# A change to a kernel

A Trainium2 kernel in raw Bass. Each change is traced through the code before it is run; then its result is given, and at the end why.

## The inputs

From the reference program:

~~~python
D_MODEL = 1024
BATCH = 1
SEQ = 512
DEPTH = 2
D_MIX = D_MODEL
D_SGU = D_MIX // 2
SGU_GROUPS = 4
SGU_GROUP_DIM = D_SGU // SGU_GROUPS
CHUNK = 128
D_ATTN = D_MIX - D_SGU
N_HEADS = 4
HEAD_DIM = D_ATTN // N_HEADS // 2
V_HEAD_DIM = 2 * HEAD_DIM
ROT_DIM = HEAD_DIM // 4
ROPE_THETA = 500000.0
Q_BLOCK = 128
D_FF = 2816
CONV_WIDTH = 3
EPS = 1e-6
D_IN = 2 * D_SGU + 3 * D_ATTN
_first_inputs = first_inputs
_narrow_inputs = first_inputs
DEPTH_2 = 1
D_RNN = D_MODEL // 2
RNN_BLOCKS = 8
RNN_BLOCK = D_RNN // RNN_BLOCKS
CONV_WIDTH_2 = 4
LRU_C = 8.0
N_HEADS_2 = 8
HEAD_DIM_2 = 64
N_KV = 2
REP = N_HEADS_2 // N_KV
D_ATT = N_HEADS_2 * HEAD_DIM_2
CMP_LEN = 32
CMP_STRIDE = 16
CMP_HIDDEN = 256
SLC_BLOCK = 64
SLC_TOPK = 16
WINDOW = 512
Q_BLOCK_2 = 64
D_FF_2 = 4 * D_MODEL
NEG = -1e30
FORCED = 1e4
_drawn_inputs = setup_inputs
def setup_inputs(seed=0):
    out = dict(first_inputs(seed))
    for name, value in second_inputs(seed + 1).items():
        if name != "x":
            out[name + "_2"] = value
    return out
def setup_inputs(seed=0):
    import zlib
    import numpy as np
    out = dict(_drawn_inputs(seed))
    spreads = {}
    factors = {'ada_b_2': 4.934,
     'conv_b_2': 7.848,
     'lru_ba_2': 64.0,
     'lru_bx_2': 24.291,
     'cmp_pos_k_2': 8.0,
     'cmp_pos_v_2': 3.628,
     'norm_rnn_out_2': 4.921,
     'norm_att_out_2': 4.714,
     'post_norm_mix_2': 3.405,
     'pre_norm_mlp_2': 3.27,
     'post_norm_mlp_2': 3.619}
    for name, (base, spread) in spreads.items():
        noise = np.random.default_rng([zlib.crc32(name.encode()), seed]).standard_normal(out[name].shape)
        drawn = base * np.exp(spread * noise) if base else spread * noise
        out[name] = __import__('jax').numpy.asarray(drawn.astype(out[name].dtype))
    for name, factor in factors.items():
        out[name] = (out[name] * factor).astype(out[name].dtype)
    return out
~~~

## The kernel

This version passes the check below. Parts that the changes do not touch are left out, as marked.

~~~python
from contextlib import ExitStack
import numpy as np
import concourse.bass as bass
from concourse import mybir
F32 = mybir.dt.float32
F32R = mybir.dt.float32r
I32 = mybir.dt.int32
ALU = mybir.AluOpType
ACT = mybir.ActivationFunctionType
AX = mybir.AxisListType
P = 128
S = 512
NT = S // P
D = 1024
DT = D // P
DEPTH = 2
HALF = D // 2
HT = HALF // P
HEADS = 4
FF = 2816
# ... lines 21 to 26 stand in the diff
CMP_LEN, CMP_STRIDE = 32, 16
NCMP = (S - CMP_LEN) // CMP_STRIDE + 1
ROT = 16
THETA = 500000.0
LRU_C = 8.0
TAPS2 = 4
LOOK = 3
# ... lines 34 to 48 left out
FT = 2 * FF // P
# ... lines 50 to 55 left out
PI_BELOW = 3.1415925
def constants():
    ident = np.eye(P, dtype=np.float32)
    half = ROT // 2
# ... lines 60 to 83 left out
C_QSCALE = C_SLOPE + HEADS2
NCONST = C_QSCALE + HEADS2 // 2
class Stripe:
    def __init__(self, kind, quarters, g0):
        self.kind, self.quarters, self.g0 = kind, quarters, g0
# ... lines 89 to 94 left out
def plan():
    order, g = {}, 0
    def add(name, kind, quarters):
        nonlocal g
        order[name] = Stripe(kind, quarters, g)
        order[name].index = len(order) - 1
        g += quarters
    for l in range(DEPTH):
        for name, kind in (("vs", "T"), ("u", "F"), ("va", "T")):
# ... lines 104 to 112 left out
        add(("down", l, FG - 1), "D2", 4)
    add(("x_rnn",), "F", 4)
    add(("kvs",), "F", 4)
    add(("cmp", 0), "C", 4)
    add(("kw",), "W", 3)
    add(("cmp", 1), "C", 4)
    add(("g_rnn",), "F", 4)
    add(("q2",), "F", 4)
    add(("out2r",), "H", 4)
# ... lines 122 to 128 stand in the diff
    first = order["kvs",].g0
    for i, (name, q) in enumerate(MIXED):
        order[mixed[name]].at[q] = first + i
    assert len(MIXED) == order["q2",].g0 - first
    return order
def raw_quarter(kind, raw, q):
    if kind == "F":
        return raw[:, :].rearrange("p (k c) -> p k c", k=DT)[:, :, q * P:(q + 1) * P]
    if kind == "Q":
        c = (q % 2) * 256 + (q // 2) * P
        return raw[:, :].rearrange("p (k c) -> p k c", k=DT)[:, :, c:c + P]
    if kind == "W":
        w = (P, P, 24)[q]
        return raw[:, 0:DT * 280].rearrange("p (k c) -> p k c", k=DT)[:, :, q * P:q * P + w]
    if kind in ("T", "C"):
        return raw[:, q * 1024:(q + 1) * 1024]
    if kind == "U":
        v = raw[:, :].rearrange("p (h k c) -> p h k c", h=2, k=DT)
        return v[:, q % 2, :, (q // 2) * P:(q // 2 + 1) * P]
    if kind == "H":
        v = raw[:, :].rearrange("p (k c) -> p k c", k=4)
# ... lines 150 to 155 stand in the diff
    if kind == "W":
        w = (P, P, 24)[q]
        return part[:, slot, 0:DT * w].rearrange("p (k c) -> p k c", k=DT)
    if kind in ("T", "C"):
# ... lines 160 to 165 stand in the diff
    def __init__(self):
        self.n, self.f, self.use = [0] * 8, [0] * 8, {}
    def take(self, key, bank, quarter=None, counted=True):
        self.use[key] = (bank, self.n[bank], self.f[bank], quarter)
        self.n[bank] += 1
        if quarter is None and counted:
# ... lines 172 to 191 left out
    def add(tile, steps):
        k = 0
        for n, count in steps:
            beside[n] = (tile, k, count)
            k += count
        assert k == (DT if tile[0] == "q2" else HT)
        ready[n + 1] = tile
# ... lines 199 to 325 left out
    for half in range(2):
# ... lines 327 to 335 left out
    for half in range(2):
        b.take(("pg2_row", half), half)
    b.ffn2 = list(b.n)
# ... lines 339 to 342 left out
def norm_plan():
    out, sq, adds, sums = {}, 0, 0, 0
    def add(e, k):
        nonlocal sq, adds, sums
        out[e] = (len(out), sq, k, adds, sums)
        sums += HEADS if e[0] == "sub" else 1
        sq += k
        if e not in RING:
            adds += k - sums_of(e)
# ... lines 352 to 374 left out
def build(nc, a):
    STR = plan()
    BK = bank_plan(STR)
    NRM = norm_plan()
    SPL = split_plan()
    stripes = list(STR.values())
    by_quarter = sorted(((st, q) for st in stripes for q in range(st.quarters)), key=lambda x: x[0].at[x[1]])
    with ExitStack() as ctx:
        def sb(name, shape, dt=F32, where=ctx):
            return where.enter_context(nc.sbuf_tensor(name, shape, dt))
        def sem(name):
            return ctx.enter_context(nc.semaphore(name))
        rt = sb("rt", [P, HEADS * NT])
        rstd = sb("rstd", [P, HEADS * NT + 1])
        ms = sb("ms", [P, 2 * NT])
        cpar = sb("cpar", [P, 17])
        small = sb("small", [P, 48])
        fgw = sb("fgw", [P, DT, 2])
        sb("to_tiles", [P, 88])
# ... lines 394 to 400 stand in the diff
        n_lo = sb("n_lo", [P, DT, S], F32R)
        zb = sb("zb", [P, 4096])
        zc = sb("zc", [P, 2048])
        with ExitStack() as part:
            za = sb("za", [P, 4096], F32, part)
        x_hi = sb("x_hi", [P, 4, S], F32R)
        x_lo = sb("x_lo", [P, 4, S], F32R)
        zy = sb("zy", [P, 4096])
        with ExitStack() as part:
# ... lines 410 to 428 stand in the diff
        free = [sem(f"free{i}") for i in range(8)]
        landed = [sem(f"landed{i}") for i in range(2)]
        whi_ready, wlo_ready = sem("whi_ready"), sem("wlo_ready")
        quarter_done = sem("quarter_done")
# ... lines 433 to 449 left out
        val_ready, hi_ready, lo_ready = sem("val_ready"), sem("hi_ready"), sem("lo_ready")
# ... lines 451 to 465 left out
        turn_out = sem("turn_out")
        tile6_done = sem("tile6_done")
        y_squared, y_eps, y_root, y_gained = sem("y_squared"), sem("y_eps"), sem("y_root"), sem("y_gained")
# ... lines 469 to 474 stand in the diff
                e.wait_ge(full[b], f + 1)
            else:
                e.wait_ge(quarter_done, quarter + 1)
            return ps[b]
        def emptied(e, key):
            b, n = BK[key][:2]
            e.wait_ge(free[b], n + 1)
        def freed(key):
            return free[BK[key][0]]
        def tiles(buf, k=4):
            return buf.rearrange("p (t s) -> p t s", t=k)
# ... lines 486 to 545 left out
        rb = [zc[:, i * 512:(i + 1) * 512] for i in range(4)]
# ... lines 547 to 559 left out
        def landed_value(st):
            return 32 * (st.index // 2 + 1)
# ... lines 562 to 570 left out
        def _(sp):
            def room(name):
                i = STR[name].index
                if i >= 2:
                    old = stripes[i - 2]
                    sp.wait_ge(whi_ready, old.end())
                    sp.wait_ge(wlo_ready, old.end())
                return i % 2
# ... lines 579 to 581 left out
            def load_f(name, w):
                slot = room(name)
# ... lines 584 to 586 left out
            def load_qk(l, i):
                slot = room(("qk", l, i))
# ... lines 589 to 591 left out
            def load_out(name, l, k0):
                slot = room((name, l))
# ... lines 594 to 644 left out
            for name, (at, k) in ROWS0.items():
                if name != "attn_norm":
                    sp.dma_start(rows[0][at:at + k, :], row_view(name)).then_inc(gains_in, 16)
            for l in range(DEPTH):
# ... lines 649 to 658 left out
                sp.wait_ge(lo_ready, SPL["sub", l] + HEADS)
# ... lines 660 to 663 left out
                for first, end in ((2, DT + 1), (DT + 1, FG)):
                    with sp.Fori(first, end) as j:
                        sp.wait_ge(whi_ready, g0 - 4 + (j - 2) * 8)
                        sp.wait_ge(wlo_ready, g0 - 4 + (j - 2) * 8)
                        load_up(STR["up", l, 2].index % 2, l, j)
                        sp.wait_ge(whi_ready, g0 + (j - 2) * 8)
                        sp.wait_ge(wlo_ready, g0 + (j - 2) * 8)
                        load_down(STR["down", l, 1].index % 2, l, j - 1)
                        if first == 2:
                            sp.wait_ge(ada_used, DT * l + j - 1)
# ... lines 674 to 676 left out
            def load_cmp(j, name):
                slot = room(("cmp", j))
# ... lines 679 to 688 left out
            for name, k0 in (("out2r", 0), ("out2", HT)):
                slot = room((name,))
                r = raw[slot][:, :].rearrange("p (k c) -> p k c", k=HT)
                v = a["w_out_2"][0][k0 * P:(k0 + HT) * P, :].rearrange("(k p) c -> p k c", p=P)
                two(slot, [(r[:, 2 * i:2 * i + 2], v[:, 2 * i:2 * i + 2]) for i in range(2)])
            def load_ff1(slot, j):
                r = raw[slot][:, :].rearrange("p (k c) -> p k c", k=DT)
                v = a["w_ff1_2"][0].rearrange("(k p) c -> p k c", p=P)
                two(slot, [(r[:, 4 * i:4 * i + 4], v[:, 4 * i:4 * i + 4, bass.ds(j * 512, 512)]) for i in range(2)])
            def load_ff2(slot, j):
                r = raw[slot][:, :].rearrange("p (k c) -> p k c", k=4)
                two(slot, [(r[:, 2 * i:2 * i + 2],
                            a["w_ff2_2"][0][bass.ds(j * 512 + i * 256, 256), :].rearrange("(k p) c -> p k c", p=P))
                           for i in range(2)])
# ... lines 703 to 716 stand in the diff
                    sp.wait_ge(out_set, 2 * t + j + 1)
                    sp.dma_start(a["out"][0, t * P:(t + 1) * P, j * S:(j + 1) * S], out_rows[:, t, j * S:(j + 1) * S])\
                        .then_inc(y_sent, 16)
            sp.wait_ge(y_sent, 16 * 2 * NT)
        @block.gpsimd
        def _(pool):
            pool.memset(ones[:, :], 1.0).then_inc(ones_set, 1)
            pool.memset(eps, EPS).then_inc(ones_set, 1)
            pool.memset(zero1, 0.0).then_inc(ones_set, 1)
            pool.memset(fgw[:, :, :], 1.0).then_inc(ones_set, 1)
# ... lines 727 to 737 stand in the diff
                for i in range(pieces[0], min(pieces[-1] + 1, LO_PARTS if st.kind == "H" else count)):
                    if st.kind == "H":
                        c = (i // 2, slice(i % 2 * 256, i % 2 * 256 + 256))
                        part = [v[:, c[0], c[1]] for v in parts]
                    else:
                        c = slice(i * n // count, (i + 1) * n // count)
                        part = [v[:, c] for v in parts]
                    last = pool.tensor_tensor(part[0], part[1], part[2], ALU.subtract)
                if pieces[-1] == LO_PARTS - 1:
                    last.then_inc(wlo_ready, 1)
# ... lines 748 to 751 left out
            def gains_and_weights():
                g = STR["ff1", 0].g0
                for half in range(2):
                    emptied(pool, ("pg1_row", half))
                row_gains(0, 3)
                lo(g, g + 1, g - 3, range(0, 2))
                row_gains(3, 5)
                lo(g, g + 1, g - 3, range(2, 4))
                row_gains(5, 6)
                lo(g + 1, g + 2, g - 2, range(0, 2))
                row_gains(6, 8)
# ... lines 763 to 774 stand in the diff
                                           pattern=[[0, DEPTH * 4], [-1, P]], channel_multiplier=1)\
                            .then_inc(sgu_masked, 1)
                with pool.Fori(0, groups - 1) as j:
                    for g in range(first, first + 8):
# ... lines 779 to 785 stand in the diff
        @block.scalar
        def _(act):
            act.dma_start(const[:, 0:P], a["consts"][:, 0:P]).then_inc(ident_in, 16)
            act.dma_start(rows[0][0:DEPTH * DT, :], row_view("attn_norm")).then_inc(gain_in, 16)
            ahead = [0]
            def hi(g, landed_at, used):
# ... lines 792 to 802 stand in the diff
                    first = [first_in[g], 16] if g < 2 else [landed[0], 32]
                    hi(g, first if g < 3 else landed_value(by_quarter[g][0]), g - 3 if g >= 4 else None)
                ahead[0] = max(ahead[0], min(upto, len(by_quarter)))
            def square(e, i, src, ready, scale=1.0):
# ... lines 807 to 818 left out
                act.activation(dst, src, ACT.Square, scale=scale).then_inc(sq_ready, 1)
            def ring_square(e, f, src, ready):
# ... lines 821 to 823 left out
                act.activation(ring[f % 4], src, ACT.Square).then_inc(sq_ready, 1)
# ... lines 825 to 827 left out
            def root(e, width):
# ... lines 829 to 834 left out
                act.activation(rt[:, 0:n], ps[b][:, 0:n], ACT.Sqrt, bias=eps, scale=1.0 / width)\
                    .then_inc(free[b], 1)
            def split_hi(k, src, dst):
                act.wait_ge(val_ready, k + 1)
                act.activation(dst, src, ACT.Copy).then_inc(hi_ready, 1)
            def split_tiles(name, count, at, shift=None):
                for f in range(count):
# ... lines 842 to 844 left out
                    else:
                        act.wait_ge(val_ready, k + 1)
                        act.activation(n_hi[:, at + f, :], tb[:, k % 3, :], ACT.Identity, bias=shift(f))\
                            .then_inc(hi_ready, 1)
            def raw_hi(e, f, ready):
                act.wait_ge(*ready)
                act.activation(n_hi[:, f, :], h[:, f, :], ACT.Copy, scale=raw_gain(e, f)).then_inc(rawhi_ready, 1)
            act.wait_ge(ones_set, 4)
            def tables():
                emptied(act, "cols0_rest")
                act.wait_ge(ang_ready, 1)
                act.activation(sinT, zc[:, 1024:1536], ACT.Sin).then_inc(rope_ready, 1)
                act.activation(cosT, zc[:, 1536:2048], ACT.Sin).then_inc(rope_ready, 1)
# ... lines 858 to 862 left out
            for l in range(DEPTH):
# ... lines 864 to 978 left out
                gq = STR["up", l, 1].g0
# ... lines 980 to 1005 left out
                g_up = STR["up", l, 0].g0
                up_steps(0, True, lambda i: ensure(g_up + min(i, 3) + 1 + LOOK))
                assert ahead[0] == gq + LOOK
                with act.Fori(1, FG - 1) as j:
                    def run_ahead(i):
                        g = gq + i + LOOK
                        hi(g, landed_value(by_quarter[g][0]) + 32 * (j - 1), g - 3 + 8 * (j - 1))
# ... lines 1013 to 1250 left out
            for f in range(DT):
# ... lines 1252 to 1254 left out
                act.activation(n_hi[:, f, :], b[:, :], ACT.Identity, bias=shift, scale=gain).then_inc(hi_ready, 1)
                act.wait_ge(lo_ready, k - 2)
                act.activation(tb[:, k % 3, :], b[:, :], ACT.Identity, bias=shift, scale=gain).then_inc(val_ready, 1)
                if f in (1, 3):
# ... lines 1259 to 1299 stand in the diff
                if half:
                    act.wait_ge(y_eps, 1 + t + 1)
                    act.wait_ge(y_squared, 2 * NT + i + 1)
                    act.activation(rt[:, t:t + 1], ysum[:, 1, t:t + 1], ACT.Sqrt, bias=ms[:, t:t + 1])\
                        .then_inc(y_root, 1)
        @block.vector
        def _(dve):
            chain = [0]
            def link(ins):
                chain[0] += 1
                ins.then_inc(dve_seq, 1)
                dve.wait_ge(dve_seq, chain[0])
            def add_square(e, i):
# ... lines 1313 to 1321 left out
                dve.tensor_tensor(ss[:, c, :], ss[:, c, :], sq[:, n % 2, :], ALU.add).then_inc(sq_used, 1)
# ... lines 1323 to 1326 left out
            def rstd_read(e):
                b = BK["rstd", e][0]
                dve.tensor_copy(rstd[:, HEADS * NT:HEADS * NT + 1], ps[b][:, S - 1:S]).then_inc(free[b], 1)
            def split_lo(k, src, hi_, lo_):
                dve.wait_ge(hi_ready, k + 1)
                dve.tensor_tensor(lo_, src, hi_, ALU.subtract).then_inc(lo_ready, 1)
            def raw_lo(e, f):
                dve.wait_ge(rawhi_ready, RAW[e] + f + 1)
                dve.scalar_tensor_tensor(n_lo[:, f, :], h[:, f, :], raw_gain(e, f), n_hi.bitcast(F32)[:, f, :],
                                         ALU.mult, ALU.subtract).then_inc(rawlo_ready, 1)
# ... lines 1337 to 1339 left out
            def norm_split(e, name, count, src, gain, at, shift=None):
                factors = norm_rstd(e) if e != ("mix2",) else filled(dve, ("rstd", e))[:, :]
                def lo_(f):
                    k = SPL[name] + f
                    hi_ = n_hi.bitcast(F32)[:, at + f, :]
                    if shift is None:
                        split_lo(k, tb[:, k % 3, :], hi_, n_lo[:, at + f, :])
                    else:
                        dve.wait_ge(hi_ready, k + 1)
                        dve.scalar_tensor_tensor(n_lo[:, at + f, :], tb[:, k % 3, :], shift(f), hi_,
                                                 ALU.add, ALU.subtract).then_inc(lo_ready, 1)
                for f in range(count):
                    k = SPL[name] + f
                    t = tb[:, k % 3, :]
                    if k >= 3:
                        dve.wait_ge(lo_ready, k - 2)
# ... lines 1356 to 1379 left out
            def angles():
                dve.wait_ge(lam_in, 16 * 8)
                for i in range(2):
                    ins = dve.tensor_tensor(lamp[:, 2 * i:2 * i + 2, :], lamv[:, 4 * i:4 * i + 2, :],
# ... lines 1384 to 1393 left out
                for i in range(2):
# ... lines 1395 to 1401 left out
                    ins = dve.tensor_scalar(r, r, -PI_BELOW, None, ALU.max)
# ... lines 1403 to 1414 left out
            def conv_parameters():
                for l in range(DEPTH):
                    pv_ = par[:, l, :].rearrange("p (g j h c) -> p g j h c", g=FG, j=2, h=2)
                    for c in range(4):
                        src = cols[:, 2 + 2 * l + c // 2, FT * (c % 2):FT * (c % 2) + FT]\
# ... lines 1420 to 1458 left out
            for l in range(DEPTH):
# ... lines 1460 to 1551 left out
                            dve.tensor_tensor_reduce(scores[n % 2][:, m, 0:w], filled(dve, ("S", l, n, m))[:, 0:w],
                                                     causal[:, S - w:S], 1.0, LOWEST, ALU.add, ALU.max,
                                                     mxs[:, c:c + 1]).then_inc(freed(("S", l, n, m)), 1)
# ... lines 1555 to 1665 left out
                def ada_step(k):
                    dve.wait_ge(ada_in, 16 * (DT * l + 1) + 16 * k)
                    if isinstance(k, int):
                        dve.wait_ge(c_ready, 1)
                        ins = dve.tensor_scalar(ada_sum, ada_w, csilu[:, k:k + 1], None, ALU.mult)
                    else:
                        dve.wait_ge(ada_used, DT * l + k)
                        ins = dve.scalar_tensor_tensor(ada_sum, ada_w, cpar[:, 16:17], ada_sum, ALU.mult, ALU.add)
# ... lines 1674 to 1715 left out
            for t in range(HT):
                dve.wait_ge(xr_begun, t + 1)
                b = filled(dve, ("x_rnn", t))
                for back in (1, 2, 3):
                    ins = dve.scalar_tensor_tensor(xc[:, t, back:S], b[:, 0:S - back],
# ... lines 1721 to 1842 left out
            def new_rows(t, halves=(0, 1)):
# ... lines 1844 to 1846 left out
                for half in halves:
# ... lines 1848 to 1851 left out
                    part = out_rows[:, t, half * S:half * S + S]
# ... lines 1853 to 1885 left out
            for f in range(DT):
                k = SPL["mlp",] + f
                dve.wait_ge(val_ready, k + 1)
# ... lines 1889 to 1892 left out
            gq = STR["ff1", 1].g0
            def square_steps(j):
                for t in range(4):
                    dve.wait_ge(free[t], n0[t] + j + 1)
                    dve.tensor_tensor(rb[t], rb[t], rb[t], ALU.mult).then_inc(val_ready, 1)
            def ff2_steps(quarter, j, tiles_=range(2 * NT)):
                for i in tiles_:
                    half, t = i // NT, i % NT
                    if t < NT - 1:
                        dve.wait_ge(row_tile_done, 6 * j + 3 * half + t + 1)
                    else:
                        dve.wait_ge(quarter_done, quarter + 2 * half + 2)
                    dve.tensor_tensor(y_token[t][half], y_token[t][half], ps[4 + t][:, :], ALU.add)\
                        .then_inc(free[4 + t], 1)
# ... lines 1907 to 1923 stand in the diff
                dve.tensor_tensor(y_token[t][half], y_token[t][half], ps[4 + i % 4][:, :], ALU.add)\
                    .then_inc(free[4 + i % 4], 1)
            def last_eps(t):
                dve.wait_ge(y_squared, 2 * NT + LAST.index((t, 0)) + 1)
                dve.tensor_scalar(ms[:, t:t + 1], ysum[:, 0, t:t + 1], EPS, None, ALU.add).then_inc(y_eps, 1)
            def last_rows(t):
                dve.wait_ge(y_root, NT + t + 1)
                link(dve.reciprocal(rstd[:, t:t + 1], rt[:, t:t + 1]))
                for half in range(2):
                    dve.wait_ge(y_gained, 2 * NT + LAST.index((t, half)) + 1)
                    part = out_rows[:, t, half * S:half * S + S]
# ... lines 1935 to 1953 left out
        def _(pe):
            def bank(key):
                b, n = BK[key][:2]
                if n:
                    pe.wait_ge(free[b], n)
                return ps[b]
            def quarter(g):
                pe.wait_ge(whi_ready, g + 1)
                pe.wait_ge(wlo_ready, g + 1)
                return w_hi[:, g % 4, :], w_lo[:, g % 4, :]
            def product(out, l_hi, l_lo, r_hi, r_lo, start, stop):
                pe.matmul(out, l_hi, r_hi, start=start, stop=False)
                pe.matmul(out, l_hi, r_lo, start=False, stop=False)
                return pe.matmul(out, l_lo, r_hi, start=False, stop=stop)
# ... lines 1968 to 2008 left out
            def features(keys, g0, split=None, beside=None):
                first = 0
                if split is not None:
                    first = 2
                    parts = [quarter(g0), quarter(g0 + 1)]
                    outs = [bank(keys[0]), bank(keys[1])]
                    for k in range(DT):
                        pe.wait_ge(lo_ready, split + k + 1)
                        for t in range(2):
                            wh, wl = parts[t]
# ... lines 2019 to 2024 left out
                for t in range(first, len(keys)):
                    wh, wl = quarter(g0 + t)
# ... lines 2027 to 2031 left out
            def tokens(keys, g0, raw=None, beside=None):
                outs = [ps[BK[key][0]] for key in keys]
                for q in range(4):
                    wh, wl = quarter(g0 + q)
# ... lines 2036 to 2049 left out
            def narrow(key, g, width):
                wh, wl = quarter(g)
# ... lines 2052 to 2056 left out
            def narrow_rows(name):
                src = turned_in[name]
# ... lines 2059 to 2101 left out
            for l in range(DEPTH):
# ... lines 2103 to 2119 left out
                def project(t, j, halves=(0, 1)):
                    g = STR["qk", l, 0].g0 + 2 * t + j
                    wh, wl = quarter(g)
# ... lines 2123 to 2152 left out
                def out_tile(name, m, x_h, x_l, ks=range(HT)):
                    wh, wl = quarter(STR[name, l].g0 + m // 2)
# ... lines 2155 to 2347 left out
            def block_products(j, first, end):
# ... lines 2349 to 2352 left out
                for q in range(first, end):
                    wh, wl = quarter(STR["cmp", j].at[q])
# ... lines 2355 to 2400 left out
            def query_products(t, first, count):
                wh, wl = quarter(STR["q2",].g0 + t)
# ... lines 2403 to 2410 left out
            def row_products(name, key, half, t, first, count):
# ... lines 2412 to 2414 left out
                for k in range(first, first + count):
                    wh, wl = quarter(STR[name,].g0 + 2 * half + k // 2)
# ... lines 2417 to 2530 left out
            for k in range(HT):
                pe.wait_ge(lo_ready, SPL["att",] + k + 1)
# ... lines 2533 to 2560 left out
            gq = STR["ff1", 1].g0
            def down_rows(g, j, turn):
                pe.wait_ge(lo_ready, SPL["act2",] + 4 * j + 4)
                for half in range(2):
                    for t in range(NT):
                        pe.wait_ge(free[4 + t], n0[4 + t] + 2 * j + half)
                        for k in range(4):
                            q = 2 * half + k // 2
                            if t == 0 and k % 2 == 0:
                                pe.wait_ge(whi_ready, g + q + 1 + turn)
                                pe.wait_ge(wlo_ready, g + q + 1 + turn)
                            wh, wl = w_hi[:, (g + q) % 4, :], w_lo[:, (g + q) % 4, :]
                            c = k % 2 * S
                            last = product(ps[4 + t][:, :], x_hi[:, k, t * P:(t + 1) * P], x_lo[:, k, t * P:(t + 1) * P],
                                           wh[:, c:c + S], wl[:, c:c + S], k == 0, k == 3)
                        if t == NT - 1:
                            last.then_inc(quarter_done, 2)
# ... lines 2578 to 2594 stand in the diff
                last.then_inc(row_tile_done, 1)
_INS = ["x", "positions", "attn_norm", "w_in", "sgu_v_norm", "sgu_w_spatial", "sgu_b_spatial", "lambda_q1",
        "lambda_k1", "lambda_q2", "lambda_k2", "subln_gain", "w_out", "ffn_norm", "w_up", "conv_w", "conv_b",
        "w_down", "final_norm", "c_2", "ada_w_2", "ada_b_2", "pre_norm_mix_2", "w_in_2", "conv_w_2", "conv_b_2",
# ... lines 2599 to 2614 left out
~~~

## The check

Each version is built for the chip and then run in the instruction-level simulator with its race detector on. The run must end, and the outputs must be finite and agree with the reference within bounds. A version can fail by a data race, a semaphore race, a deadlock, NaN or inf, wrong values, a read of memory that it has not written, or a refusal by the build. The simulator fills memory that was never written with NaN and refuses most reads of bytes that still belong to an earlier tile. The race detector takes semaphore waits and drains, with what follows from them, as order. Queue order serves between TensorE's matmuls and transposes, except in the row-tile case below; on another engine it does not order a compute instruction's write after an earlier compute instruction's read, whatever the distance. It also counts as data races, when nothing orders them, two engines on one PSUM bank and 32-partition quadrant, reads included; two matmuls from different row tiles of one tiling mode into one bank and quadrant; and two Pool instructions in which different Q7 cores both read or both write the same 16 partitions, the cores being counted from each operand's start partition. A wait on an engine's compute instruction covers its earlier compute instructions. Most reads of SBUF or PSUM bytes last written under another tensor's name are refused, padding included.

## Change 1, to the kernel above

~~~diff
--- before.py
+++ after.py
@@ -21,6 +21,7 @@
 FG = FF // 256
 FF2 = 4096
 FG2 = FF2 // 512
+SEVEN_FROM = 2
 EPS = 1e-6
 NEG = -1e30
 HEADS2 = 8
@@ -122,7 +123,7 @@
     add(("out2",), "H", 4)
     add(("ff1", 0), "F", 4)
     for j in range(1, FG2):
-        add(("ff1", j), "F", 4)
+        add(("ff1", j), "F" if j < SEVEN_FROM else "S", 4 if j < SEVEN_FROM else 7)
         add(("ff2", j - 1), "H", 4)
     add(("ff2", FG2 - 1), "H", 4)
     mixed = {"kvs": ("kvs",), "cmp0": ("cmp", 0), "kw": ("kw",), "cmp1": ("cmp", 1), "g_rnn": ("g_rnn",)}
@@ -150,6 +151,11 @@
         return v[:, 2 * (q % 2):2 * (q % 2) + 2, (q // 2) * S:(q // 2 + 1) * S]
     k = int(kind[1])
     return raw[:, 0:k * D].rearrange("p (k c) -> p k c", k=k)[:, :, q * 256:(q + 1) * 256]
+SUM_AT = (None, 1, None, 0, 2, None, None)
+SUM_DONE = (None, 2, 3, 1, 4, None, None)
+def weight_block(raw, k_half, m_half):
+    v = raw[:, :].rearrange("p (k c) -> p k c", k=DT)
+    return v[:, 4 * k_half:4 * k_half + 4, 256 * m_half:256 * m_half + 256]
 def split_quarter(kind, part, slot, q):
     if kind in ("F", "U", "Q"):
         return part[:, slot, :].rearrange("p (k c) -> p k c", k=DT)
@@ -160,6 +166,8 @@
         return part[:, slot, :]
     if kind == "H":
         return part[:, slot, :].rearrange("p (k c) -> p k c", k=2)
+    if kind == "S":
+        return part[:, slot, :].rearrange("p (k c) -> p k c", k=4)
     k = int(kind[1])
     return part[:, slot, 0:k * 256].rearrange("p (k c) -> p k c", k=k)
 class Banks:
@@ -394,7 +402,10 @@
         raw = [sb(f"raw{i}", [P, 4096]) for i in range(2)]
         w_hi = sb("w_hi", [P, 4, 1024], F32R)
         w_lo = sb("w_lo", [P, 4, 1024], F32R)
-        h = sb("h", [P, DT, S])
+        with ExitStack() as part:
+            h = sb("h", [P, DT, S], F32, part)
+        sb("first_of_h", [P, 6 * S])
+        t_h = sb("t_h", [P, 2 * S], F32R)
         with ExitStack() as part:
             n_f32 = sb("n_f32", [P, 2, DT, S], F32, part)
         n_hi = sb("n_hi", [P, DT, S], F32R)
@@ -410,19 +421,29 @@
             tb = sb("tb", [P, 3, S], F32, part)
         cb_hi = sb("cb_hi", [P, 16, 64], F32R)
         sb("rest_of_tb", [P, S])
-        sq = sb("sq", [P, 2, S])
-        ss = sb("ss", [P, 2, S])
+        with ExitStack() as part:
+            sq = sb("sq", [P, 2, S], F32, part)
+            ss = sb("ss", [P, 2, S], F32, part)
+        t_sq = sb("t_sq", [P, 2 * S], F32R)
+        t_ss = sb("t_ss", [P, 2 * S], F32R)
         blkw = sb("blkw", [P, 2, HT, P])
         with ExitStack() as part:
             rotF = sb("rotF", [P, 2, S], F32, part)
         cb_lo = sb("cb_lo", [P, 16, 64], F32R)
-        zd = sb("zd", [P, 3328])
+        with ExitStack() as part:
+            zd = sb("zd", [P, 3328], F32, part)
+        t_zd = sb("t_zd", [P, 3, 2 * S], F32R)
+        sb("rest_of_zd", [P, 256])
         cw2 = [sb(f"cw2_{i}", [P, 2, P]) for i in range(2)]
         ones = sb("ones", [P, P])
         cols = sb("cols", [P, 6, P])
         par = sb("par", [P, DEPTH, FG * 16])
         more = sb("more", [P, 144])
-        const = sb("const", [P, NCONST])
+        with ExitStack() as part:
+            const = sb("const", [P, NCONST], F32, part)
+        sb("first_of_const", [P, 2 * P])
+        t_const = sb("t_const", [P, 2 * S], F32R)
+        sb("rest_of_const", [P, NCONST - 2 * P - 2 * S])
         banks = ctx.enter_context(nc.psum_tensor("ps", [P, 8 * S], F32))
         ps = [banks[:, i * S:(i + 1) * S] for i in range(8)]
         full = [sem(f"full{i}") for i in range(8)]
@@ -469,6 +490,32 @@
         rows_set, h_squared, h_eps, h_root = sem("rows_set"), sem("h_squared"), sem("h_eps"), sem("h_root")
         diag_ready = sem("diag_ready")
         row_tile_done = sem("row_tile_done")
+        t_value, t_hi, t_split = sem("t_value"), sem("t_hi"), sem("t_split")
+        w_sums, last_lo, mixed = sem("w_sums"), sem("last_lo"), sem("mixed")
+        wsum = [h[:, 2 * i:2 * i + 2, :].rearrange("p a b -> p (a b)").rearrange("p (k c) -> p k c", k=4)
+                for i in range(4)]
+        def source(st, q):
+            raw_ = raw[st.index % 2]
+            if st.kind != "S":
+                return raw_quarter(st.kind, raw_, q)
+            if SUM_AT[q] is not None:
+                return wsum[SUM_AT[q]]
+            return weight_block(raw_, *((0, 0), None, (0, 1), None, None, (1, 1), (1, 0))[q])
+        def four(buf):
+            return buf.rearrange("p (k c) -> p k c", k=4)
+        t_parts = [t_zd[:, 0, :], t_zd[:, 1, :], t_zd[:, 2, :], t_const[:, :],
+                   cb_lo[:, :, :].rearrange("p a b -> p (a b)"), t_h[:, :], t_sq[:, :], t_ss[:, :]]
+        t_his, t_los = [four(v) for v in t_parts[0:4]], [four(v) for v in t_parts[4:8]]
+        T1, T2, T3, T4 = 0, 2, 1, 3
+        def half_of(buf, k_half, n_half):
+            return buf[:, 4 * k_half:4 * k_half + 4, 256 * n_half:256 * n_half + 256]
+        def c_block(m_half, n_half):
+            return tiles(zc[:, :])[:, 2 * m_half:2 * m_half + 2, 256 * n_half:256 * n_half + 256]
+        SEVEN_BANK = (0, 1, 2, 3, 0, 1, 2)
+        def seven_free(j, i):
+            b = SEVEN_BANK[i]
+            uses = SEVEN_BANK.count(b)
+            return free[b], BK.ffn2[b] + SEVEN_FROM + (j - SEVEN_FROM) * uses + SEVEN_BANK[:i].count(b)
         def filled(e, key):
             b, _, f, quarter = BK[key]
             if quarter is None:
@@ -703,14 +750,9 @@
             load_ff1(room(("ff1", 0)), 0)
             load_ff1(room(("ff1", 1)), 1)
             load_ff2(room(("ff2", 0)), 0)
-            g0 = STR["ff1", 2].g0
-            with sp.Fori(2, FG2) as j:
-                sp.wait_ge(whi_ready, g0 - 4 + (j - 2) * 8)
-                sp.wait_ge(wlo_ready, g0 - 4 + (j - 2) * 8)
-                load_ff1(STR["ff1", 2].index % 2, j)
-                sp.wait_ge(whi_ready, g0 + (j - 2) * 8)
-                sp.wait_ge(wlo_ready, g0 + (j - 2) * 8)
-                load_ff2(STR["ff2", 1].index % 2, j - 1)
+            for j in range(2, FG2):
+                load_ff1(room(("ff1", j)), j)
+                load_ff2(room(("ff2", j - 1)), j - 1)
             load_ff2(room(("ff2", FG2 - 1)), FG2 - 1)
             for t in range(NT):
                 for j in range(2):
@@ -727,11 +769,15 @@
             pool.memset(blkw[:, :, :, :], 0.0).then_inc(blk_zero, 1)
             def lo(g, value, used, pieces=range(LO_PARTS)):
                 st, q = by_quarter[g]
+                if st.kind == "S" and q == 6:
+                    pool.wait_ge(last_lo, (st.index - STR["ff1", SEVEN_FROM].index) // 2 + 1)
+                    pool.memset(small[:, 42:43], 0.0).then_inc(wlo_ready, 1)
+                    return
                 if pieces[0] == 0:
                     if used is not None:
                         pool.wait_ge(quarter_done, used)
                     pool.wait_ge(whi_ready, value)
-                parts = (split_quarter(st.kind, w_lo, g % 4, q), raw_quarter(st.kind, raw[st.index % 2], q),
+                parts = (split_quarter(st.kind, w_lo, g % 4, q), source(st, q),
                          split_quarter(st.kind, w_hi.bitcast(F32), g % 4, q))
                 n = parts[0].shape[1]
                 count = min(n, LO_PARTS)
@@ -763,12 +809,9 @@
                 pool.wait_ge(rows_set, 2 * NT)
                 lo(g + 1, g + 2, g - 2, range(2, 4))
             done = 0
-            for first, groups in [(STR["up", l, 1].g0, FG) for l in range(DEPTH)] + [(STR["ff1", 1].g0, FG2)]:
+            for first, groups in [(STR["up", l, 1].g0, FG) for l in range(DEPTH)]:
                 for g in range(done, first):
-                    if g == STR["ff1", 0].g0:
-                        gains_and_weights()
-                    if g - STR["ff1", 0].g0 not in (0, 1):
-                        lo(g, g + 1, g - 3 if g >= 4 else None)
+                    lo(g, g + 1, g - 3 if g >= 4 else None)
                     if g == 3:
                         pool.wait_ge(sguw_in, 16)
                         pool.affine_select(out=sguw, in_=sguw, compare_op=ALU.is_ge, fill=0.0, base=0,
@@ -779,7 +822,10 @@
                         lo(g, g + 1 + j * 8, g - 3 + j * 8)
                 done = first + 8 * (groups - 1)
             for g in range(done, len(by_quarter)):
-                lo(g, g + 1, g - 3)
+                if g == STR["ff1", 0].g0:
+                    gains_and_weights()
+                if g - STR["ff1", 0].g0 not in (0, 1):
+                    lo(g, g + 1, g - 3)
             for i, (t, half) in enumerate(LAST):
                 pool.wait_ge(*last_added(i))
                 pool.tensor_tensor(y_gain[t][half], y_token[t][half], pg2_row[half], ALU.mult).then_inc(y_gained, 1)
@@ -792,11 +838,13 @@
                 st, q = by_quarter[g]
                 if isinstance(landed_at, list):
                     act.wait_ge(*landed_at)
+                elif st.kind == "S" and SUM_DONE[q] is not None:
+                    act.wait_ge(w_sums, 4 * ((st.index - STR["ff1", SEVEN_FROM].index) // 2) + SUM_DONE[q])
                 elif q == 0:
                     act.wait_ge(landed[st.index % 2], landed_at)
                 if used is not None:
                     act.wait_ge(quarter_done, used)
-                act.activation(split_quarter(st.kind, w_hi, g % 4, q), raw_quarter(st.kind, raw[st.index % 2], q),
+                act.activation(split_quarter(st.kind, w_hi, g % 4, q), source(st, q),
                                ACT.Copy).then_inc(whi_ready, 1)
             def ensure(upto):
                 for g in range(ahead[0], min(upto, len(by_quarter))):
@@ -1259,41 +1307,52 @@
                     ensure(STR["ff1", 0].g0 + 3 + f // 2)
             n0 = BK.ffn2
             gq = STR["ff1", 1].g0
-            def ff1_steps(j, first, run_ahead, last=False):
-                if not first:
-                    act.wait_ge(lo_ready, SPL["act2",] + 4 * j)
+            def hidden_hi(j, hi_=x_hi):
                 for t in range(4):
-                    run_ahead(t)
-                    act.wait_ge(quarter_done, STR["ff1", 0].g0 + t + 1 if first else gq + t + 1 + 8 * (j - 1))
+                    split_hi(SPL["act2",] + 4 * j + t, rb[t], hi_[:, t, :])
+            def ff1_relu(j):
+                g = STR["ff1", j].g0
+                act.wait_ge(lo_ready, SPL["act2",] + 4 * j)
+                for t in range(4):
+                    ensure(g + t + 1 + LOOK)
+                    act.wait_ge(quarter_done, g + t + 1)
                     act.activation(rb[t], ps[t][:, :], ACT.Relu).then_inc(free[t], 1)
-                if last:
-                    run_ahead(4)
-                    run_ahead(5)
-                    act.wait_ge(quarter_done, gq + 4 + 8 * (j - 1))
-                    for t in range(4):
-                        split_hi(SPL["act2",] + 4 * j + t, rb[t], n_hi[:, t, :])
-                    run_ahead(6)
-                    run_ahead(7)
-                    return
-                for i in range(4, 8):
-                    run_ahead(i)
-                if not first:
-                    act.wait_ge(quarter_done, gq + 8 * j)
-                for t in range(4):
-                    split_hi(SPL["act2",] + 4 * j + t, rb[t], x_hi[:, t, :])
-            g_up = STR["ff1", 0].g0
-            ff1_steps(0, True, lambda i: ensure(g_up + min(i, 3) + 1 + LOOK))
-            assert ahead[0] == gq + LOOK
-            with act.Fori(1, FG2 - 1) as j:
-                def run_ahead(i):
-                    g = gq + i + LOOK
-                    hi(g, landed_value(by_quarter[g][0]) + 32 * (j - 1), g - 3 + 8 * (j - 1))
-                ff1_steps(j, False, run_ahead)
-            ahead[0] = gq + 8 * (FG2 - 2) + LOOK
-            ff1_steps(FG2 - 1, False, lambda i: ensure(gq + 8 * (FG2 - 2) + i + 1 + LOOK), last=True)
-            assert ahead[0] == min(gq + 8 * (FG2 - 1) + LOOK, len(by_quarter))
+            def part_hi(n, i, src):
+                act.wait_ge(t_value, n)
+                act.activation(t_his[i], src, ACT.Copy).then_inc(t_hi, 1)
+            ff1_relu(0)
+            hidden_hi(0)
+            ff1_relu(1)
+            part_hi(1, T1, wsum[2])
+            part_hi(2, T3, wsum[0])
+            part_hi(3, T2, wsum[1])
+            ensure(gq + 8)
+            part_hi(4, T4, wsum[0])
+            ensure(gq + 10)
+            act.wait_ge(quarter_done, gq + 8)
+            ensure(gq + 11)
+            hidden_hi(1)
+            ensure(gq + 12)
+            for j in range(SEVEN_FROM, FG2):
+                g = STR["ff1", j].g0
+                act.wait_ge(lo_ready, SPL["act2",] + 4 * j)
+                act.wait_ge(quarter_done, g + 1)
+                act.activation(c_block(0, 0), ps[0][:, :].rearrange("p (m c) -> p m c", m=2), ACT.Copy)\
+                    .then_inc(free[0], 1)
+                for upto in range(5, 12):
+                    ensure(g + upto)
+                if j == FG2 - 1:
+                    act.wait_ge(quarter_done, g + 7)
+                    hidden_hi(j, n_hi)
+                    ensure(g + 15)
+                else:
+                    ensure(g + 13)
+                    act.wait_ge(quarter_done, g + 11)
+                    ensure(g + 14)
+                    hidden_hi(j)
+                    ensure(g + 15)
+            assert ahead[0] == len(by_quarter)
             for i, (t, half) in enumerate(LAST):
-                ensure(gq + 8 * (FG2 - 1) + i // 2 + 1 + LOOK)
                 act.wait_ge(*last_added(i))
                 act.activation(squared[NT * half + t], y_token[t][half], ACT.Square, scale=D ** -0.5,
                                accum_out=ysum[:, half, t:t + 1]).then_inc(y_squared, 1)
@@ -1907,17 +1966,100 @@
             def hidden2_lo(j, hi_=x_hi, lo_=x_lo):
                 for t in range(4):
                     split_lo(SPL["act2",] + 4 * j + t, rb[t], hi_.bitcast(F32)[:, t, :], lo_[:, t, :])
+            def part_sum(out, a_, b_, op, done=False):
+                if done:
+                    dve.tensor_tensor(out, a_, b_, op).then_inc(t_value, 1)
+                else:
+                    link(dve.tensor_tensor(out, a_, b_, op))
+            def whole(out, k_half, n_half):
+                part_sum(out, half_of(n_hi.bitcast(F32), k_half, n_half), half_of(n_lo.bitcast(F32), k_half, n_half), ALU.add)
+            def part_lo(n, i, src):
+                dve.wait_ge(t_hi, n)
+                dve.tensor_tensor(t_los[i], src, t_his[i].bitcast(F32), ALU.subtract).then_inc(t_split, 1)
+            def weight_sums(j):
+                st = STR["ff1", j]
+                raw_ = raw[st.index % 2]
+                dve.wait_ge(landed[st.index % 2], landed_value(st))
+                if j > SEVEN_FROM:
+                    dve.wait_ge(whi_ready, STR["ff1", j - 1].g0 + 5)
+                    dve.wait_ge(wlo_ready, STR["ff1", j - 1].g0 + 5)
+                n = 4 * (j - SEVEN_FROM)
+                a11, a12, a21, a22 = (weight_block(raw_, 0, 0), weight_block(raw_, 1, 0), weight_block(raw_, 0, 1),
+                                      weight_block(raw_, 1, 1))
+                dve.tensor_tensor(wsum[0], a21, a22, ALU.add).then_inc(w_sums, 1)
+                dve.wait_ge(w_sums, n + 1)
+                dve.tensor_tensor(wsum[1], wsum[0], a11, ALU.subtract).then_inc(w_sums, 1)
+                dve.tensor_tensor(a21, a11, a21, ALU.subtract).then_inc(w_sums, 1)
+                dve.wait_ge(w_sums, n + 2)
+                dve.tensor_tensor(wsum[2], a12, wsum[1], ALU.subtract).then_inc(w_sums, 1)
+            def mix_products(j):
+                g = STR["ff1", j].g0
+                u2 = tb[:, 0, :].rearrange("p (m c) -> p m c", m=2)
+                step = [0]
+                def add(out, a_, i, op, last_use, then=None):
+                    dve.wait_ge(quarter_done, g + i + 1)
+                    ins = dve.tensor_tensor(out, a_, ps[SEVEN_BANK[i]][:, :].rearrange("p (m c) -> p m c", m=2), op)
+                    if last_use:
+                        ins.then_inc(free[SEVEN_BANK[i]], 1)
+                        dve.wait_ge(seven_free(j, i)[0], seven_free(j, i)[1] + 1)
+                    else:
+                        link(ins)
+                dve.wait_ge(seven_free(j, 0)[0], seven_free(j, 0)[1] + 1)
+                add(u2, c_block(0, 0), 1, ALU.add, True)
+                add(c_block(1, 0), u2, 2, ALU.add, True)
+                add(c_block(0, 1), u2, 3, ALU.add, False)
+                add(c_block(1, 1), c_block(1, 0), 3, ALU.add, True)
+                dve.wait_ge(whi_ready, g + 7)
+                st = STR["ff1", j]
+                dve.tensor_tensor(split_quarter("S", w_lo, (g + 6) % 4, 6), source(st, 6),
+                                  split_quarter("S", w_hi.bitcast(F32), (g + 6) % 4, 6), ALU.subtract).then_inc(last_lo, 1)
+                add(c_block(0, 1), c_block(0, 1), 4, ALU.add, True)
+                add(c_block(1, 0), c_block(1, 0), 5, ALU.subtract, True)
+                for t in (2, 3):
+                    dve.scalar_tensor_tensor(rb[t], rb[t], 0.0, rb[t], ALU.max, ALU.mult).then_inc(mixed, 1)
+                add(c_block(0, 0), c_block(0, 0), 6, ALU.add, True)
+                dve.wait_ge(mixed, 4 * (j - SEVEN_FROM) + 2)
+                for t in (0, 1):
+                    dve.scalar_tensor_tensor(rb[t], rb[t], 0.0, rb[t], ALU.max, ALU.mult).then_inc(mixed, 1)
+                dve.wait_ge(mixed, 4 * (j - SEVEN_FROM) + 4)
+            def second_steps(j, tiles_):
+                ff2_steps(STR["ff2", j].g0, j, tiles_)
             square_steps(0)
             dve.wait_ge(val_ready, SPL["act2",] + 4)
             hidden2_lo(0)
-            with dve.Fori(1, FG2 - 1) as j:
-                square_steps(j)
-                ff2_steps(gq + 4 + 8 * (j - 1), j - 1)
-                hidden2_lo(j)
-            square_steps(FG2 - 1)
-            ff2_steps(gq + 4 + 8 * (FG2 - 2), FG2 - 2, range(2))
-            hidden2_lo(FG2 - 1, n_hi, n_lo)
-            ff2_steps(gq + 4 + 8 * (FG2 - 2), FG2 - 2, range(2, 2 * NT))
+            ta, tb_, tc = wsum[0], wsum[1], wsum[2]
+            whole(ta, 0, 1)
+            whole(tb_, 0, 0)
+            part_sum(tc, ta, tb_, ALU.subtract, True)
+            dve.wait_ge(t_value, 1)
+            whole(tb_, 1, 1)
+            part_sum(ta, tb_, ta, ALU.subtract, True)
+            dve.wait_ge(t_value, 2)
+            part_sum(tb_, tb_, tc, ALU.subtract, True)
+            square_steps(1)
+            part_lo(1, T1, tc)
+            part_lo(2, T3, ta)
+            part_lo(3, T2, tb_)
+            dve.wait_ge(t_split, 2)
+            whole(ta, 1, 0)
+            part_sum(ta, tb_, ta, ALU.subtract, True)
+            second_steps(0, range(NT))
+            part_lo(4, T4, ta)
+            dve.wait_ge(t_split, 4)
+            weight_sums(SEVEN_FROM)
+            second_steps(0, range(NT, 2 * NT))
+            hidden2_lo(1)
+            for j in range(SEVEN_FROM, FG2):
+                mix_products(j)
+                if j == FG2 - 1:
+                    second_steps(j - 1, range(2))
+                    hidden2_lo(j, n_hi, n_lo)
+                    second_steps(j - 1, range(2, 2 * NT))
+                else:
+                    second_steps(j - 1, range(NT))
+                    weight_sums(j + 1)
+                    second_steps(j - 1, range(NT, 2 * NT))
+                    hidden2_lo(j)
             def last_add(i):
                 t, half = LAST[i]
                 dve.wait_ge(row_tile_done, 6 * (FG2 - 1) + i + 1)
@@ -2578,17 +2720,36 @@
                         else:
                             last.then_inc(row_tile_done, 1)
             up(STR["ff1", 0].g0, 0, SPL["mlp",], beside=last_columns)
-            with pe.Fori(1, FG2 - 1) as j:
-                up(gq, j)
-                down_rows(gq + 4, j - 1, 8 * (j - 1))
-            up(gq, FG2 - 1)
-            down_rows(gq + 4, FG2 - 2, 8 * (FG2 - 2))
+            up(gq, 1)
+            down_rows(STR["ff2", 0].g0, 0, 0)
+            xs = [(n_hi, n_lo, 0, 0), T2, T3, T1, (n_hi, n_lo, 1, 1), T4, (n_hi, n_lo, 1, 0)]
+            def seven_products(j):
+                g = STR["ff1", j].g0
+                if j == SEVEN_FROM:
+                    pe.wait_ge(t_split, 4)
+                for i, x in enumerate(xs):
+                    wh, wl = quarter(g + i)
+                    pe.wait_ge(*seven_free(j, i))
+                    out = ps[SEVEN_BANK[i]]
+                    if isinstance(x, int):
+                        x_h, x_l = t_his[x], t_los[x]
+                    else:
+                        x_h, x_l = half_of(x[0], x[2], x[3]), half_of(x[1], x[2], x[3])
+                    for m in range(2):
+                        for k in range(4):
+                            c = k * 256 + m * P
+                            last = product(out[:, 256 * m:256 * m + 256], wh[:, c:c + P], wl[:, c:c + P],
+                                           x_h[:, k, :], x_l[:, k, :], k == 0, k == 3)
+                    last.then_inc(quarter_done, 1)
+            for j in range(SEVEN_FROM, FG2):
+                seven_products(j)
+                down_rows(STR["ff2", j - 1].g0, j - 1, 0)
             pe.wait_ge(lo_ready, SPL["act2",] + 4 * FG2)
             for i, (t, half) in enumerate(LAST):
                 b = 4 + i % 4
                 pe.wait_ge(free[b], n0[b] + 2 * (FG2 - 1) + i // 4)
                 for k in range(4):
-                    wh, wl = quarter(gq + 8 * (FG2 - 1) + 2 * half + k // 2)
+                    wh, wl = quarter(STR["ff2", FG2 - 1].g0 + 2 * half + k // 2)
                     c = k % 2 * S
                     last = product(ps[b][:, :], n_hi[:, k, t * P:(t + 1) * P], n_lo[:, k, t * P:(t + 1) * P],
                                    wh[:, c:c + S], wl[:, c:c + S], k == 0, k == 3)
~~~

### Trace

1. The hunks, in order.
   - `SEVEN_FROM = 2`. Stripes `ff1` 2..7 become kind "S" with 7 quarters.
   - `SUM_AT`, `SUM_DONE`, `weight_block` and an "S" view of the split rings are added.
   - Aliases are added: `t_h` over the end of `h`, `t_sq`, `t_ss`, `t_zd`, `t_const`, and `cb_lo` reused.
   - Six semaphores are added: `t_value`, `t_hi`, `t_split`, `w_sums`, `last_lo`, `mixed`. `wsum` views in `h`, `c_block` and `seven_free` come with them.
   - SP: the dynamic loop becomes a Python loop through `room`.
   - Pool: quarter 6 of an S stripe is only a memset after `last_lo`, and the ff1 loop is unrolled.
   - ACT: new `hi` waits, and `ff1_steps` becomes `ff1_relu`, `part_hi` and `hidden_hi`.
   - DVE: block sums, `weight_sums` and `mix_products` replace `square_steps` for j >= 2.
   - PE: `seven_products` replaces `up` for j >= 2, and quarter indices come from `STR`.

2. Are the seven products the right algebra? With A = W transposed, `wsum[0]`=A21+A22=S1, `wsum[1]`=S1-A11=S2, in-place a21=A11-A21=S3, and `wsum[2]`=A12-S2=S4. On the input side T1=B12-B11, T3=B22-B12, T2=B22-T1, T4=T2-B21. The source list gives A11, S2, S3, S1, S4, A22, A12. `xs` gives B11, T2, T3, T1, B22, T4, B21. In `mix_products`, u2=P(A11B11)+P(S2T2). Then C21 starts as u2+S3T3, C12 as u2+S1T1 and C22 as C21+S1T1. Then C12 += S4B22, C21 -= A22T4 and C11 += A12B21. This is the Winograd form, and `max(x,0)*x` is relu squared. The values close.

3. Aliases. `t_zd` is 3*1024 words plus 256, which is 3328. `t_h` covers words 3072..4095 of `h`, while `wsum[0..2]` cover 0..3071 and `wsum[3]` is not used. Each `t_` operand is written under its own name by `part_hi` or `part_lo` before PE waits `t_split` 4. The last earlier uses of `h`, `zd` and `const` lie in lines left out and are not guessed at.

4. Does DVE rewrite a sum too early? `tc` ends at `t_value` 1, waited before `tb_` becomes B22. T3 ends at 2, waited before `tb_` becomes T2. `whole(ta, 1, 0)` follows `t_split` 2, which follows `t_hi` 2, so both readers of T3 are finished. `part_lo(3)` reads T2 after `t_hi` 3, which ACT gave after `t_value` 3. The Trainium skill's VectorE page warns that the drain does not make a same-engine read-after-write safe. Here semaphores carry it.

5. Weight sums. For j=2, n=0: S1 gives `w_sums` 1, waited before S2 and before S3 overwrites a21. S4 waits for 2. ACT quarters 1, 2, 3, 4 wait 2, 3, 1, 4, matching `SUM_DONE`. For j=3 the `wsum` buffers are rewritten after `whi_ready` and `wlo_ready` reach g+5, which covers quarters 0..4, all readers of the sums. The DMA into `raw` waits `old.end()`, and the last `wlo_ready` follows `last_lo`. Closed.

6. Banks. At j=2, `seven_free` for i=0..6 gives n0+2 on banks 0..3, then n0+3 on banks 0, 1, 2. The count is 2 after ff1 0 and 1. ACT frees bank 0 once, and DVE frees 1, 2, 3, 0, 1, 2. At j=3 bank 0 needs n0+4 and bank 3 needs n0+3, which match. At j=7 bank 0 needs n0+12, which is 2+5*2. The next ACT increment of `free[0]` comes after `lo_ready` for stripe j, which DVE gives after its own waits on that bank. No two incrementers compete.

7. Ring slots. DVE writes `w_lo` slot (g+6)%4 after `whi_ready` g+7, which ACT gave after `quarter_done` g+3, so quarter g+2 has left that slot. Pool's memset then carries `wlo_ready`. Closed.

8. First trips of the schedule, gq = `ff1` 1. ACT runs `ff1_relu(0)`, `hidden_hi(0)`, `ff1_relu(1)`, three `part_hi`, `ensure(gq+8)`, `part_hi(4)`, `ensure(gq+10)`. Quarter gq+9 needs `w_sums` 2. DVE reaches `weight_sums(2)` after `second_steps(0, range(NT))` and `part_lo(4)`, neither of which needs gq+9. ACT then waits `quarter_done` gq+8 and runs `hidden_hi(1)`. No cycle here.

9. Who releases `hidden_hi`? It calls `split_hi(SPL["act2",] + 4 * j + t, ...)`, whose first line is `act.wait_ge(val_ready, k + 1)`. With B = `SPL["act2",]`, `square_steps(0)` raises `val_ready` to B+4, consistent with `dve.wait_ge(val_ready, SPL["act2",] + 4)`, and `square_steps(1)` raises it to B+8. The removed block contained the later `square_steps(j)` calls, the only source of the further four per stripe.

10. Does `mix_products` supply them instead? Its squares for t in (2, 3) end `.then_inc(mixed, 1)`, and those for (0, 1) also end `.then_inc(mixed, 1)`. Its other increments are `free`, `last_lo` and the link semaphore. `second_steps` raises only `free[4+t]`, `weight_sums` only `w_sums`, and `hidden2_lo` only `lo_ready`. The added ACT, PE and Pool lines never raise `val_ready`.

11. Following j=2: ACT copies C11, ensures up to g+13, waits `quarter_done` g+11, ensures g+14, then asks for `val_ready` >= B+9 while it stands at B+8. DVE finishes `mix_products(2)` with `mixed` 4, `second_steps(1)` and `weight_sums(3)`, then `hidden2_lo(2)` waits `hi_ready` B+9, which only that ACT instruction gives. PE may run `seven_products(3)` partly, but `down_rows` for j=2 needs `lo_ready` B+12. SP and Pool starve behind them. Nothing can advance.

12. Weighing. The algebra, ring and bank counts close, and the aliases rest partly on unseen last uses. The missing `val_ready` increments are certain on every schedule, at the first seven-product stripe. The forecast is a run that stops with ACT waiting on `val_ready` and DVE on `hi_ready`.

Verdict before the run: it deadlocks (chance of passing: 3 in 100).

### Result

The version deadlocked.

~~~text
DeadlockException: Deadlock detected!
simulate(): machine quiescent with 17 timeline(s) still parked — deadlock:
  core 0 I-13427: parked on SemWait { wait: SyncWait { sync_type: semaphore, id: 118, ant_name: Some("whi_ready"), wait_mode: sem_ge_imm, wait_value: Some(294), wait_reg: None }, receive_overhead_ns: 12 }
  core 0 I-1473: parked on SemWait { wait: SyncWait { sync_type: semaphore, id: 118, ant_name: Some("whi_ready"), wait_mode: sem_ge_imm, wait_value: Some(294), wait_reg: None }, receive_overhead_ns: 35 }
  core 0 I-3581: parked on SemWait { wait: SyncWait { sync_type: semaphore, id: 159, ant_name: Some("val_ready"), wait_mode: sem_ge_imm, wait_value: Some(95), wait_reg: None }, receive_overhead_ns: 8 }
  core 0 I-471: parked on SemWait { wait: SyncWait { sync_type: semaphore, id: 118, ant_name: Some("whi_ready"), wait_mode: sem_ge_imm, wait_value: Some(297), wait_reg: None }, receive_overhead_ns: 0 }
[cut]
~~~

## Trying a fix

Step 11 found it: `val_ready` 95 is its B+9, so B is 86 and the count stands at 94. The `whi_ready` waits for 294 and 297 starve behind it. The rest is cut. `hidden_hi` must wait for `mixed`, all four squares, since tiles 2 and 3 finish first.

~~~diff
--- before.py
+++ after.py
@@ -1309,6 +1309,11 @@
             gq = STR["ff1", 1].g0
             def hidden_hi(j, hi_=x_hi):
+                if j >= SEVEN_FROM:
+                    act.wait_ge(mixed, 4 * (j - SEVEN_FROM) + 4)
                 for t in range(4):
-                    split_hi(SPL["act2",] + 4 * j + t, rb[t], hi_[:, t, :])
+                    if j < SEVEN_FROM:
+                        split_hi(SPL["act2",] + 4 * j + t, rb[t], hi_[:, t, :])
+                    else:
+                        act.activation(hi_[:, t, :], rb[t], ACT.Copy).then_inc(hi_ready, 1)
             def ff1_relu(j):
                 g = STR["ff1", j].g0
~~~

The wait is for `mixed` 4 at stripe 2 and 24 at stripe 7, exactly what DVE gives before `hidden2_lo`. DVE waits for the same count, so the next stripe's increments are ordered after it. `hi_ready` keeps its four per stripe. The remaining risk is a fault hidden behind the stop: an alias over `const`, `h` or `sq` whose last use is not printed, or wrong values. Passing is likely. Chance of passing: 82 in 100.

The patched version passed the check.

The run confirms that the stop is gone and no second fault shows in the check; the patched version was not run on a chip. The patch cures the fault and keeps the whole change. "`hidden_hi` must wait for `mixed`" is too strong: raising `val_ready` four times in `mix_products`, with ACT waiting for all four, would serve too. At stripes 2 to 6 the code already orders the copies after the squares: ACT has waited for `quarter_done` g+11, whose last matmuls wait for `free[4 + t]` from `second_steps(j - 1, range(NT))`, which DVE runs after all four squares. Only at stripe 7, where ACT waits for g+7 alone, does the added wait itself order them.

## Why change 1 failed

The rule comes from the code: a wait for a count needs that many increments, from some instruction that does not itself depend on the wait. Before the change `square_steps(j)` gave `val_ready` once per tile, in the order in which `split_hi` asked for it. A chip would hang too, since the Trainium skill's page on debugging hangs lists unsatisfiable semaphore waits as a usual cause; not run.

The trace in hindsight. The trace's forecast was right, by the real cause. Steps 9 to 11 decided it.



The result agrees with step 11's guess that PE gets partly into `seven_products(3)`. The printed messages name no engine, but a wait for 294 = g+15 fits its fourth quarter and 297 = g+18 fits SP's `room` for `ff1` 4, both with g = 279. The patched version leaves the lines of steps 2 to 7 alone and passes, so their algebra, aliases, ring and bank counts satisfy the check. That includes the last uses of `h`, `zd` and `const`, which step 3 left open. The trace named no second fault.

To carry over. When a change replaces the instructions that produced a value, list every semaphore the old ones raised and compare its total with each consumer's wait on every trip of the new path.
